# A change to a kernel

A Trainium2 kernel in raw Bass. Each change is traced through the code before it is run; then its result is given, and at the end why.

## The inputs

From the reference program:

~~~python
D_MODEL = 1024
BATCH = 1
SEQ = 256
DEPTH = 1
N_MOD = 6
EPS = 1e-6
GM_CHUNK = 128
GM_HEAD = 128
GM_GROUPS = D_MODEL // GM_HEAD
GM_WIDTH = GM_GROUPS * GM_HEAD
SSM_INNER = 2 * D_MODEL
SSM_HEAD_DIM = 64
SSM_HEADS = SSM_INNER // SSM_HEAD_DIM
SSM_GROUPS = 8
SSM_STATE = 128
SSM_CONV = 4
SSM_CHUNK = 128
CONV_DIM = SSM_INNER + 2 * SSM_GROUPS * SSM_STATE
D_FF = 4 * D_MODEL
IN_SIZES = (GM_WIDTH, GM_WIDTH, SSM_INNER, CONV_DIM, SSM_HEADS, D_MODEL, D_MODEL)
IN_WIDTH = sum(IN_SIZES)
DEPTH_2 = 2
N_MIXERS = 3
D_FF_2 = 2816
LN_EPS = 1e-5
DEEPNORM_ALPHA = (2 * DEPTH_2) ** 0.25
DEEPNORM_BETA = (8 * DEPTH_2) ** -0.25
A_HEADS = 8
A_HEAD_DIM = D_MODEL // A_HEADS
MOBA_BLOCK = 256
MOBA_TOPK = 3
MOBA_Q_CHUNK = 32
REL_BUCKETS = 32
REL_MAX_EXACT = REL_BUCKETS // 2
REL_MAX_DIST = 128
POOL_WINDOWS = (2, 4, 8, 16)
POOL_GROUP = D_MODEL // len(POOL_WINDOWS)
C_HEADS = 4
C_HEAD_DIM = D_MODEL // C_HEADS
C_CONV = 4
C_CHUNK = 64
_drawn_inputs = setup_inputs
def setup_inputs(seed=0):
    out = dict(first_inputs(seed))
    for name, value in second_inputs(seed + 1).items():
        if name != "x":
            out[name + "_2"] = value
    return out
def setup_inputs(seed=0):
    import zlib
    import numpy as np
    out = dict(_drawn_inputs(seed))
    spreads = {}
    factors = {'b_mod': 3.4,
     'gm_norm_w': 22.004,
     'gm_bs': 4.761,
     'conv_b': 8.0,
     'd_skip': 6.682,
     'ssm_norm_w': 6.571,
     'rel_bias_2': 4.799}
    for name, (base, spread) in spreads.items():
        noise = np.random.default_rng([zlib.crc32(name.encode()), seed]).standard_normal(out[name].shape)
        drawn = base * np.exp(spread * noise) if base else spread * noise
        out[name] = jnp.asarray(drawn.astype(out[name].dtype))
    for name, factor in factors.items():
        out[name] = (out[name] * factor).astype(out[name].dtype)
    return out
~~~

## The kernel

This version passes the check below. Parts that the changes do not touch are left out, as marked.

~~~python
import concourse.bass as bass
from concourse import mybir
from contextlib import ExitStack
F32 = mybir.dt.float32
F32R = mybir.dt.float32r
ACT = mybir.ActivationFunctionType
ALU = mybir.AluOpType
AX = mybir.AxisListType
P = 128
T = 256
TT = T // P
D = 1024
KD = D // P
CHUNK = 512
PANEL = 4 * CHUNK
BANKS = 4
# ... lines 17 to 63 left out
STAGES = (
# ... lines 65 to 68 left out
    ("pool_in", 8, 2, "keep"), ("pool_group", 2, 2, "scale"), ("pool_out", 8, 2, "deep"),
# ... lines 70 to 72 left out
NORMED = ("out", "ff2", "down0", "att_out", "down1", "down2", "pool_out", "down3")
SUMMED_AHEAD = tuple(n for n in NORMED if n not in ("out", "att_out", "pool_out"))
WIDE = ("ff1", "gu0", "gu1", "gu2", "gu3")
LONG = ("ff2", "down0", "down1", "down2", "down3")
COUNTED = {
    "activated": ("glu",),
    "multiplied": ("relu2", "glu"),
    "operand": ("relu2", "glu"),
}
URGENT = ("add1", "deep", "keep", "scale")
# ... lines 83 to 87 left out
def before(sem, stage):
    mixed = 4 if sem == "operand" else 0
# ... lines 90 to 97 left out
    for stage, g, p in DENSE[KD:]:
# ... lines 99 to 128 left out
def two_blocks(nc, panels, x_in, c_in, cols_in, heads_in, ws_in, bs_in, wdt_in, rel_in, onehot_in, inv_in,
               skew, cum_rows, out):
    ctx = ExitStack()
    with ctx:
# ... lines 133 to 138 left out
        XS = sb("XS", [P, KD, 2, T])
        st = sb("st", [P, 4, T])
        part = sb("part", [P, 2, T])
        ident = sb("ident", [P, P])
# ... lines 143 to 225 left out
        c_keep = sb("c_keep", [P, D], F32, inv_stack)
        inv_stack.close()
        second.close()
        banks = ctx.enter_context(nc.psum_tensor("banks", [P, 2 * BANKS, CHUNK], F32))
        def sem(name):
            return ctx.enter_context(nc.semaphore(name))
        loaded = [sem(f"panel_loaded_{r}") for r in range(RAW)]
        x_landed = [sem(f"x_landed_{b}") for b in range(4)]
        rows_landed = [sem(f"rows_landed_{r}") for r in range(ROW_SLOTS)]
        panel_hi, panel_lo, half_used = sem("panel_hi"), sem("panel_lo"), sem("half_used")
        taken, activated, multiplied = sem("banks_taken"), sem("activated"), sem("multiplied")
        operand_hi, operand_lo = sem("operand_hi"), sem("operand_lo")
        first_bank_done = sem("first_bank_done")
        half_taken = {name: sem(f"{name}_taken") for name in GROUP_ORDER}
        bank_done, bank_x = sem("bank_done"), sem("bank_x")
        act_step = sem("act_step")
        vec_step = sem("vec_step")
        S = {n: sem(n) for n in (
            "params_loaded c_loaded late_loaded consts_ready c_spread late_panel c_kept c_silu c_rowed c_moved scales_raised "
            "v_folded x_folded x_log rel_hi rel_split v_log mod_used mod_taken ws_loaded dt_got silu_done mix_sum "
            "norm_whole norm_squares stat_log mean_sum x_early squares stat_sums stat_var stat_root stat_mean norm_part norm_centred norm_y norm_hi norm_lo norm_x "
            "ident_r_ready "
            "sgu_vn sgu_vt sgu_vcopy sgu_mix sgu_y sgu_hi sgu_lo ws_masked "
# ... lines 249 to 255 stand in the diff
        block = ctx.enter_context(nc.Block())
        xb = XS[:, :, 0, :]
        sq = XS[:, :, 1, :]
        c_late = xbc[:, 16:20, :].rearrange("p b t -> p (b t)")
        causal = part[:, :, :].rearrange("p a t -> p (a t)")[:, 0:3 * P]
        ev8 = ev[:, :, :, :].rearrange("p a b t -> p (a b) t")
        def decay(n):
            flat = ev[:, :, :, :].rearrange("p a b t -> p (a b t)")
            return flat[:, n % 2 * 6 * P:(n % 2 + 1) * 6 * P]
        def output_bank(n):
            return 5 + 2 * (n % 2)
        def xdt(g, t):
            return XS[:, 4 + 2 * (g % 2) + t, 1, :]
        def stat_bank(stage):
            if stage in ("x", "v"):
                return {"x": 4, "v": 7}[stage]
            return BANKS * ((FIRST_GROUP[INDEX[stage] + 1] - 1) % 2)
        att_group = FIRST_GROUP[INDEX["att_out"]] % 2
        NEAR, FAR = BANKS * att_group, BANKS * (1 - att_group)
        def value_bank(g, t):
            return (NEAR, FAR + 2)[g] + t
        def score_bank(h):
            return FAR + h % 2
        def head_bank(h):
            return NEAR + (2 if h == HEADS - 1 else 3)
        def att_half(i):
            return FIRST_PANEL[INDEX["vals"]] + i // 2, i % 2
# ... lines 283 to 288 stand in the diff
            if not (isinstance(value, int) and value <= 0):
                eng.wait_ge(s, value)
        def groups(eng, s, body):
            n = STAGES[s][2]
            if n >= 4:
                with eng.Fori(0, n // 2) as turn:
                    body(2 * turn, 0, turn)
                    body(2 * turn + 1, 1, turn)
                if n % 2:
                    body(n - 1, 0, None)
            else:
                for g in range(n):
                    body(g, g % 2, None)
        def by_bank(s, g):
            return STAGES[s][0] in NORMED and isinstance(g, int) and g == STAGES[s][2] - 1
        def bank_count(s, b):
            return (BANKS - 1) * NORMED.index(STAGES[s][0]) + b + 1
        def split_slot(s, u, p):
            return (FIRST_PANEL[s] + 2 * u + p) % SPLIT
        def raw_turn(q):
            return (q + MODS) // RAW
        def ahead(s, g, u, turn, p):
            q = FIRST_PANEL[s] + 2 * g + p + SPLIT
            place = FIRST_PANEL[s] + 2 * u + p + SPLIT
# ... lines 313 to 324 left out
        def run(eng, s, split, take_up):
            kb, n, kind = STAGES[s][1:4]
            if kb == 8:
                def body(g, u, turn):
                    split(*ahead(s, g, u, turn, 0))
                    last = kind in URGENT and isinstance(g, int) and g == n - 1
                    if last and STAGES[s][0] in NORMED:
                        take_up(s, g, (FIRST_GROUP[s] + u) % 2)
                    elif last:
# ... lines 334 to 341 left out
            for q in range(FIRST_PANEL[s], FIRST_PANEL[s + 1]):
                a = q + SPLIT
                last = q == FIRST_PANEL[s + 1] - 1
                alone = last and STAGES[s][0] in NORMED
# ... lines 346 to 352 left out
        def split_after(split, stage_name, half):
            q = FIRST_PANEL[INDEX[stage_name] + 1] - 1 + SPLIT
# ... lines 355 to 357 left out
        def _(sp):
            sp.dma_start(c_one[:, :], c_in).then_inc(S["c_loaded"], 16)
            sp.dma_start(rel[0:32, :], rel_in).then_inc(S["rel_loaded"], 16)
            sp.dma_start(onehot[:, :], onehot_in).then_inc(S["rel_loaded"], 16)
            for b in range(0, KD, 2):
                sp.dma_start(xb[:, b:b + 2, :], x_in[:, b:b + 2, :]).then_inc(x_landed[b // 2], 16)
# ... lines 364 to 383 left out
            for g in range(4):
                sp.wait_ge(S["norm_x"], KD * 5 + 2 * (g + 1))
                two = slice(2 * g, 2 * g + 2)
                sp.dma_start(out[:, two, :], xb[:, two, :]).then_inc(S["x_stored"], 16)
            sp.wait_ge(S["x_stored"], 64)
        @block.gpsimd
        def _(pool):
            pool.memset(ident[:, :], 0.0).then_inc(S["consts_ready"], 1)
# ... lines 392 to 396 left out
            pool.affine_select(out=ident[:, :], in_=ident[:, :], compare_op=ALU.not_equal, fill=1.0,
# ... lines 398 to 401 left out
            pool.memset(rel[32:33, :], MASKED).then_inc(S["rel_masked"], 1)
# ... lines 403 to 405 left out
            pool.wait_ge(S["rev_copied"], 7)
            pool.wait_ge(S["rev_other"], 1)
            pool.dma_start(skew.rearrange("q (h t) -> q h t", t=BIAS_COLS), rev[:, :, :]).then_inc(S["rev_stored"], 16)
# ... lines 409 to 425 left out
            def gating(m):
                pool.wait_ge(S["y_skip"], m + 1)
                pool.tensor_tensor(xbc[:, m, :], xbc[:, m, :], z_t[:, m, :], ALU.mult).then_inc(S["y_gated"], 1)
# ... lines 429 to 431 left out
                pool.tensor_tensor(sq[:, m % 4, :], xbc[:, m, :], xbc[:, m, :], ALU.mult).then_inc(S["y_sq"], 1)
# ... lines 433 to 478 left out
            for h in range(HEADS):
                pool.dma_start(near[:, h, :], skewed[:, h * BIAS_COLS:h * BIAS_COLS + T]).then_inc(S["near_loaded"], 16)
            def add_first_group(n):
                k = n - 2
                done = BANKS * SUMMED_AHEAD.index(NORMED[k])
                pool.wait_ge(taken, FIRST_GROUP[INDEX[NORMED[k]]] + 1)
# ... lines 485 to 502 left out
            for i in range(6):
                if NORMED[i + 2] in SUMMED_AHEAD:
                    add_first_group(4 + i)
                if NORMED[i + 2] == "down2":
# ... lines 507 to 511 left out
                for m in range(KD if i < 5 else 0):
                    at = COLS["ln_b"] + KD * i + m
                    pool.tensor_scalar(xb[:, m, :], xb[:, m, :], cols[:, at:at + 1], None, ALU.add)\
                        .then_inc(S["norm_x"], 1)
        @block.tensor
        def _(pe):
            def products(group_u, q, panel_slot, operand, k, starts, stops, chunks=range(4), ready=None, rounded=None, each=None,
                         blocks=range(BANKS), wide=False):
                def wide_product(b, c):
                    bank, at, kk = banks[:, BANKS * group_u + b, :], c * CHUNK + b * P, k + c - chunks[0]
                    pe.matmul(bank, w_hi[:, panel_slot, at:at + P], operand[:, kk, :, :].rearrange("p a t -> p (a t)"),
                              start=starts and c == chunks[0], stop=False)
                    return pe.matmul(bank[:, 0:T], w_lo[:, panel_slot, at:at + P], operand[:, kk, 0, :], start=False,
                                     stop=stops and c == chunks[-1])
                def product(b, c):
# ... lines 527 to 533 left out
                    pe.matmul(acc, w_lo[:, panel_slot, at:at + P], operand[:, kk, 0, :],
                              start=starts and c == chunks[0], stop=False)
                    pe.matmul(acc, w_hi[:, panel_slot, at:at + P], operand[:, kk, 1, :], start=False, stop=False)
                    return pe.matmul(acc, w_hi[:, panel_slot, at:at + P], operand[:, kk, 0, :],
                                     start=False, stop=stops and c == chunks[-1])
                def whole_block(c):
# ... lines 540 to 543 left out
                    for acc, at in accs:
                        pe.matmul(acc, w_lo[:, panel_slot, at:at + P], operand[:, kk, 0, :],
                                  start=starts and c == chunks[0], stop=False)
                        pe.matmul(acc, w_hi[:, panel_slot, at:at + P], operand[:, kk, 0, :], start=False, stop=False)
                    ready(kk + 1)
                    for rest, (acc, at) in zip(rests, accs):
                        last = pe.matmul(rest, w_hi[:, panel_slot, at:at + P], operand[:, kk, 1, :], start=False,
                                         stop=stops and c == chunks[-1])
                    return last
                if each is not None:
                    pe.wait_ge(panel_lo, 2 * q + 1)
                    for b in blocks:
                        for c in range(4):
# ... lines 557 to 561 left out
                            elif c == 3:
# ... lines 563 to 581 left out
            def stage_k8(name, operand, ready=None, rounded=None):
                s = INDEX[name]
                def body(g, u, turn):
                    for p in range(2):
# ... lines 586 to 588 left out
                        if name == "pool_in" and g == 1 and p == 1:
                            products((FIRST_GROUP[s] + u) % 2, FIRST_PANEL[s] + 3, split_slot(s, u, p), operand, 4, False, True,
                                     each=S["pool_block"], blocks=POOL_BLOCKS)
                            continue
                        products((FIRST_GROUP[s] + u) % 2, FIRST_PANEL[s] + 2 * g + p, split_slot(s, u, p), operand, 4 * p,
# ... lines 594 to 609 left out
            def operand_of(name, blocks):
                return lambda k: pe.wait_ge(operand_lo, before("operand", INDEX[name]) + -(-k // blocks))
            def stage_long(name, operand, kb, ready):
                s = INDEX[name]
                for q in range(panels_of(STAGES[s])):
# ... lines 615 to 617 left out
                    for g, chunks in parts.items():
# ... lines 619 to 623 left out
                        products((FIRST_GROUP[s] + g) % 2, FIRST_PANEL[s] + q, (FIRST_PANEL[s] + q) % SPLIT, operand, k,
                                 k == 0, k + len(chunks) == kb, chunks=chunks,
                                 each=bank_done if k + len(chunks) == kb and by_bank(s, g) else None, wide=g == 0)
            def plan_half(q, half, operand, ready=None):
# ... lines 628 to 630 left out
                for h, bank in enumerate(PLAN_BANKS[stage, g]):
# ... lines 632 to 634 left out
                    for b in (2 * h, 2 * h + 1):
                        acc = banks[:, bank, b % 2 * T:b % 2 * T + T]
                        for c in (2 * half, 2 * half + 1):
# ... lines 638 to 641 left out
                            pe.matmul(acc, w_lo[:, q % SPLIT, at:at + P], operand[:, k, 0, :],
                                      start=p == 0 and c == 0 and b % 2 == 0, stop=False)
                            pe.matmul(acc, w_hi[:, q % SPLIT, at:at + P], operand[:, k, 1, :], start=False, stop=False)
                            last = pe.matmul(acc, w_hi[:, q % SPLIT, at:at + P], operand[:, k, 0, :], start=False,
# ... lines 646 to 649 left out
            def front_half(k, half):
                pe.wait_ge(panel_lo, 2 * k + half + 1)
                pe.wait_ge(S["norm_lo"], k + 1)
                if k == 0:
                    pe.wait_ge(S["rev_copied"], 7 if half else 2)
# ... lines 655 to 662 left out
            def stats(n, mean, stage=None):
                b = stat_bank(stage)
                if stage in NORMED:
                    k = NORMED.index(stage)
                    mean_at, square_at = banks[:, b, 0:T], banks[:, b + 1, 0:T]
# ... lines 668 to 672 left out
                    if mean:
                        if not late:
                            whole(mean_at, 0, True)
                        pe.matmul(mean_at, mean_w[:, :], xb[:, KD - 2, :], start=late, stop=False)
                        pe.wait_ge(taken, FIRST_GROUP[INDEX[stage] + 1])
                        last = pe.matmul(mean_at, mean_w[:, :], xb[:, KD - 1, :], start=False, stop=not late)
                        if not late:
                            last.then_inc(S["mean_sum"], 1)
                    if not late:
                        pe.wait_ge(S["norm_squares"], k + 1 - (k > NORMED.index("att_out")))
                        whole(square_at, 1, True)
                    if late:
                        pe.wait_ge(S["squares"], KD * n + KD - 1)
                        pe.matmul(square_at, mean_w[:, :], sq[:, KD - 2, :], start=True, stop=False)
                        whole(mean_at, 0, False).then_inc(S["mean_sum"], 1)
# ... lines 688 to 701 left out
            def busy_border(stage):
                k, bank = NORMED.index(stage) + 1, stat_bank(stage) + 3
# ... lines 704 to 710 left out
            def bias_rows(first, n):
                for h in range(first, first + n):
                    if h == 4:
                        pe.wait_ge(S["c_rowed"], 1)
                    if h in (5, 7):
                        pe.wait_ge(S["rev_copied"], h - 4)
                    if h == 6:
                        pe.wait_ge(S["rev_other"], 1)
                    to = banks[:, REV_BANK[h], :]
                    pe.matmul(to, rel_r[:, 0, h:h + 1].to_broadcast([33, P]), onehot_r[:, :], start=True, stop=False)
                    pe.matmul(to, rel_r[:, 1, h:h + 1].to_broadcast([33, P]), onehot_r[:, :], start=False, stop=True)\
                        .then_inc(S["rev_done"], 1)
# ... lines 723 to 752 left out
            def v_turned(j):
# ... lines 754 to 756 left out
                for m in (2 * j, 2 * j + 1):
                    for t in range(TT):
                        last = pe.transpose(banks[:, 5 + j % 3, (m % 2 * TT + t) * P:(m % 2 * TT + t + 1) * P],
                                            v_t[:, m, t * P:t * P + P], ident[:, :])
# ... lines 761 to 814 left out
            def scores_and_tokens(g):
# ... lines 816 to 822 left out
                for t in range(TT):
                    for m in range(2):
                        last = pe.transpose(banks[:, 4, (2 * t + m) * P:(2 * t + m + 1) * P],
                                            xbc[:, 2 * g + m, t * P:t * P + P], ident[:, :])
# ... lines 827 to 926 left out
            def att_transpose(h):
# ... lines 928 to 930 left out
                for n in range(3):
                    last = pe.transpose(banks[:, NEAR + 2, n * P:n * P + P], probs[:, h % 4, n * P:n * P + P], ident[:, :])
# ... lines 933 to 966 left out
                pe.wait_ge(taken, FIRST_GROUP[s] - 1 + n)
                pe.wait_ge(S["pool_lo"], n + 1)
                for b in POOL_BLOCKS if n else range(BANKS):
                    m = BANKS * (1 - n) + b
                    if n and b == 0:
                        pe.wait_ge(S["pool_lo"], 3)
                    for k in range(2):
                        at = (2 * n + b // 2) * CHUNK + k * T + (b % 2) * P
                        pair = PG[:, m // 2 * 2 + k, :, :]
                        acc = banks[:, pool_bank(n, b), 0:T]
                        pe.matmul(acc, w_lo[:, POOLED % SPLIT, at:at + P], pair[:, 0, :], start=k == 0, stop=False)
                        pe.matmul(acc, w_hi[:, POOLED % SPLIT, at:at + P], pair[:, 1, :], start=False, stop=False)
                        last = pe.matmul(acc, w_hi[:, POOLED % SPLIT, at:at + P], pair[:, 0, :],
                                         start=False, stop=k == 1)
                last.then_inc(half_used, 1)
            def pool_ready(k):
                n, b = (k - 1) // BANKS, (k - 1) % BANKS
                if b == BANKS - 1:
                    pe.wait_ge(taken, FIRST_GROUP[s] + n + 1)
                else:
                    pe.wait_ge(S["pool_y_lo"], (BANKS - 1) * n + b + 1)
            stage_k8("pool_out", H, pool_ready)
            stats(norm[0], True, "pool_out")
# ... lines 990 to 995 stand in the diff
                for half in halves:
                    if half == 0:
                        act.wait_ge(loaded[r], 16 * turn + 16)
                    need(act, half_used, 2 * (q - SPLIT if behind is None else behind) + half + 1)
                    w = slice(half * PANEL // 2, (half + 1) * PANEL // 2)
                    act.activation(w_hi[:, sl, w], raw[:, r, w], ACT.Copy).then_inc(panel_hi, 1)
            def square(s, g, b):
                if b < BANKS - 1:
                    act.wait_ge(bank_x, bank_count(s, b))
                else:
                    act.wait_ge(taken, FIRST_GROUP[s] + g + 1)
                act.activation(sq[:, BANKS * g + b, :], xb[:, BANKS * g + b, :], ACT.Square).then_inc(S["squares"], 1)
            def group_banks(G):
                return banks[:, BANKS * G:BANKS * G + BANKS, 0:T]
            def products_done(s, g):
                act.wait_ge(half_used, 2 * through(s, g))
            def stage(name, post):
                run(act, INDEX[name], split, post)
            def nothing(s, g, G):
                pass
            def keep_rest(s, g, G, to):
                products_done(s, g)
                act.activation(to, banks[:, BANKS * G:BANKS * G + BANKS, T:2 * T], ACT.Copy).then_inc(S["rest_kept"], 1)
            def round_into(dest, blocks=BANKS):
                view = dest[:, :, 0, :].rearrange("p (g b) t -> p g b t", b=blocks)
                def post(s, g, G):
                    act.wait_ge(multiplied, before("multiplied", s) + g + 1)
                    act.activation(view[:, g, :, :], ev[:, G, 0:blocks, :], ACT.Copy).then_inc(operand_hi, 1)
                return post
            def glu_post(s, g, G):
                need(act, operand_lo, before("operand", s) + g - 1)
# ... lines 1027 to 1029 left out
                round_into(HH, 2)(s, g, G)
            def relu2_post(s, g, G):
                need(act, operand_lo, before("operand", s) + g - 1)
                keep_rest(s, g, G, ev[:, G, :, :])
                round_into(HH)(s, g, G)
            def squares_post(s, g, G):
                if by_bank(s, g):
                    act.preload_act_table_set("natural_log_exp_and_others")
                    for b in range(BANKS):
                        if b == BANKS - 1 and STAGES[s][0] in SUMMED_AHEAD:
                            split_after(split, STAGES[s][0], 0)
                        square(s, g, b)
                    return
                act.wait_ge(taken, FIRST_GROUP[s] + g + 1)
                act.activation(by_group(sq)[:, g, :, :], by_group(xb)[:, g, :, :], ACT.Square)\
                    .then_inc(S["squares"], BANKS)
            act.wait_ge(S["tiny_set"], 2)
            def load_table(func):
                act.activation(tiny[:, 1:2], tiny[:, 0:1], func).then_inc(act_step, 1)
            def root(n):
                load_table(ACT.Sqrt)
                act.wait_ge(S["stat_var"], n + 1)
                act.activation(st[:, 1, :], st[:, 1, :], ACT.Sqrt).then_inc(S["stat_root"], 1)
# ... lines 1053 to 1059 stand in the diff
                    act.wait_ge(S["stat_var"], n + 1)
                    act.activation(st[:, 1, :], st[:, 1, :], ACT.Ln).then_inc(S["stat_log"], 1)
                    act.wait_ge(S["stat_log"], n - 3)
                else:
                    act.wait_ge(S["stat_sums"], n + 1)
                    act.activation(st[:, 1, :], banks[:, stat_bank(stage_name) + 1, 0:T], ACT.Ln, bias=tiny[:, 2:3])\
                        .then_inc(S["stat_var"], 1)
                    act.wait_ge(S["stat_var"], n + 1)
                act.activation(st[:, 2, :], st[:, 1, :], ACT.Exp, scale=-0.5).then_inc(S["stat_root"], 1)
            def norm_rounded(k, src, bias, stage_name):
                for m in range(KD):
                    act.wait_ge(S["norm_y"], KD * k + m + 1)
                    if bias is None:
                        ins = act.activation(H[:, m, 0, :], src[:, m, :], ACT.Copy)
                    else:
                        ins = act.activation(H[:, m, 0, :], src[:, m, :], ACT.Identity, bias=bias[:, m:m + 1])
                    ins.then_inc(S["norm_hi"], 1)
                    if m == 3:
                        split_after(split, stage_name, 1)
            def rev_copy(h):
                act.wait_ge(S["rev_done"], h + 1)
                act.activation(rev[:, h, :], banks[:, REV_BANK[h], :], ACT.Copy).then_inc(S["rev_copied"], 1)
            def x_square(b):
                act.wait_ge(x_landed[b // 2], 16)
                act.activation(sq[:, b:b + 2, :], xb[:, b:b + 2, :], ACT.Square).then_inc(S["squares"], 2)
# ... lines 1085 to 1095 left out
            act.activation(st[:, 1, :], st[:, 1, :], ACT.Ln).then_inc(S["x_log"], 1)
            act.wait_ge(S["x_log"], 1)
            act.activation(st[:, 2, :], st[:, 1, :], ACT.Exp, scale=-0.5).then_inc(S["stat_root"], 1)
# ... lines 1099 to 1117 left out
            act.activation(ident_r[:, :], ident[:, :], ACT.Copy).then_inc(S["ident_r_ready"], 1)
            act.wait_ge(S["late_loaded"], 32)
            act.activation(wdt_r[:, :, 0, :], wdt[:, :, :], ACT.Copy).then_inc(S["wdt_hi"], 1)
            def bank_ready(stage, g, h):
                if stage in ("v", "u"):
                    act.wait_ge(half_used, 2 * KD - (stage == "v"))
                elif h == 0:
# ... lines 1125 to 1127 left out
            def evict(dest, func, stage, g, h, scale=1.0):
                bank_ready(stage, g, h)
                at = BANKS * g + 2 * h
                act.activation(dest[:, at:at + 2, :].rearrange("p b t -> p (b t)"), banks[:, PLAN_BANKS[stage, g][h], :],
                               func, scale=scale).then_inc(half_taken[stage], 1)
            def v_squares(g, h):
                act.wait_ge(half_taken["v"], taken_count("v", g, h))
                at = BANKS * g + 2 * h
                act.activation(sq[:, at:at + 2, :], v_t[:, at:at + 2, :], ACT.Square).then_inc(S["squares"], 2)
            def first_taps(g, h):
# ... lines 1138 to 1140 left out
                for b in (2 * h, 2 * h + 1):
                    m = BANKS * g + b
                    w, c0 = COLS["conv_w"] + CONV * m + CONV - 1, COLS["conv_b"] + m
                    act.activation(ev[:, n % 2, b, :], banks[:, PLAN_BANKS["xbc", g][h], b % 2 * T:b % 2 * T + T],
                                   ACT.Identity, bias=cols[:, c0:c0 + 1], scale=cols[:, w:w + 1])\
# ... lines 1146 to 1150 left out
            def copy_turned(j):
                act.wait_ge(S["sgu_vt"], j + 1)
                act.activation(v_nat[:, 2 * j:2 * j + 2, :, :].rearrange("p m t d -> p (m t d)"),
                               banks[:, 5 + j % 3, :], ACT.Copy).then_inc(S["sgu_vcopy"], 1)
            def sgu_rounded(j):
                act.wait_ge(S["sgu_y"], j + 1)
                act.activation(YA[:, 2 * j:2 * j + 2, 0, :], u_t[:, 2 * j:2 * j + 2, :], ACT.Copy).then_inc(S["sgu_hi"], 1)
            def logs_and_roots():
# ... lines 1159 to 1163 left out
                act.activation(st[:, 1, :], st[:, 1, :], ACT.Ln).then_inc(S["v_log"], 1)
                act.wait_ge(S["v_log"], 1)
                act.activation(st[:, 2, :], st[:, 1, :], ACT.Exp, scale=-0.5).then_inc(S["stat_root"], 1)
# ... lines 1167 to 1169 left out
            def decay_gaps(n):
                act.wait_ge(rows_landed[n % ROW_SLOTS], 16 * (n // ROW_SLOTS) + 16)
                for r in range(2):
                    h = 2 * n + r
                    for t, (at, size) in enumerate(((0, T), (T, P))):
                        gaps = rows[:, n % ROW_SLOTS, 3 * P * r + at:3 * P * r + at + size]
                        act.activation(gaps, gaps, ACT.Relu, bias=dtv[:, 4, t, h:h + 1], scale=-1.0)\
                            .then_inc(S["decay_gaps"], 1)
            owed = None
            for q in range(KD - SPLIT, FILL):
# ... lines 1180 to 1187 left out
                if n == 15:
                    act.wait_ge(S["cum_done"], 1)
                    act.activation(cum_row[:, :], banks[0:32, 6, 0:3 * P], ACT.Copy).then_inc(S["cum_copied"], 1)
                for half in range(2):
# ... lines 1192 to 1196 left out
                    if ends and name == "z":
                        if g == 0 and half == 0:
                            act.wait_ge(S["rev_stored"], 16)
# ... lines 1200 to 1229 left out
            def decays(n):
# ... lines 1231 to 1235 left out
                act.activation(decay(n), rows[:, n % ROW_SLOTS, :], ACT.Exp, scale=-1.0).then_inc(S["exp_done"], 1)
            def y_roots(first, count):
# ... lines 1238 to 1241 left out
                act.activation(st[:, at:at + count, :], st[:, at:at + count, :], ACT.Ln).then_inc(S["y_log"], count)
                act.wait_ge(S["y_log"], first + count)
                act.activation(st[:, at:at + count, :], st[:, at:at + count, :], ACT.Exp, scale=-0.5)\
                    .then_inc(S["y_root"], count)
            def y_hi(g):
                act.wait_ge(S["y_f"], 2 * (g + 1))
                act.activation(YB[:, 2 * g:2 * g + 2, 0, :], xbc[:, 2 * g:2 * g + 2, :], ACT.Copy).then_inc(S["y_hi"], 1)
# ... lines 1249 to 1254 left out
            for n in range(PAIRS):
# ... lines 1256 to 1263 left out
                elif n + 1 < PAIRS:
# ... lines 1265 to 1281 left out
            for q in range(AT["branch_ssm", 0, 0], len(DENSE)):
# ... lines 1283 to 1286 left out
                for half in range(2):
                    if p == 3:
                        view = MX[:, BANKS * g + 2 * half:BANKS * g + 2 * half + 2, 0, :]
                        act.wait_ge(S["mix_sum"], 2 * g + half + 1)
                        act.activation(view, ev8[:, BANKS * g + 2 * half:BANKS * g + 2 * half + 2, :], ACT.Copy, scale=0.5)\
# ... lines 1292 to 1303 left out
            norm_rounded(2, xb, None, "ff2")
            norms = [3]
            def layer_norm(stage_name, last=False):
                border_root(norms[0] + 1, True, stage_name)
                at = COLS["ln_b"] + KD * (norms[0] - 3)
                if not last:
                    norm_rounded(norms[0], xb, cols[:, at:at + KD], stage_name)
                else:
                    for m in range(KD):
                        act.wait_ge(S["norm_y"], KD * norms[0] + m + 1)
                        act.activation(xb[:, m, :], xb[:, m, :], ACT.Identity, bias=cols[:, at + m:at + m + 1])\
# ... lines 1315 to 1330 left out
            def probs_turned(h):
# ... lines 1332 to 1334 left out
                act.activation(probs_t[:, h % 4, :], banks[:, NEAR + 2, 0:3 * P], ACT.Copy).then_inc(S["pt_copied"], 1)
            def head_rounded(h):
                act.wait_ge(S["o_done"], h + 1)
                act.activation(AO[:, h, 0, :], banks[:, head_bank(h), 0:T], ACT.Copy).then_inc(S["o_hi"], 1)
            for i in range(14):
# ... lines 1340 to 1343 left out
                if i in (3, 7):
                    for t in range(TT):
                        act.activation(v_tok[:, t, i // 4 * CHUNK:i // 4 * CHUNK + CHUNK], banks[:, value_bank(i // 4, t), :],
                                       ACT.Copy).then_inc(S["v_copied"], 1)
# ... lines 1348 to 1351 left out
            for b in range(BANKS):
# ... lines 1353 to 1356 left out
                act.activation(sq[:, b, :], xb[:, b, :], ACT.Square).then_inc(S["squares"], 1)
# ... lines 1358 to 1364 left out
            def pool_kept():
                s = INDEX["pool_in"]
                products_done(s, 0)
                act.activation(pu[:, BANKS:KD, PAD:], group_banks(FIRST_GROUP[s] % 2), ACT.Copy).then_inc(taken, 1)
            def pool_pair_kept(w):
# ... lines 1370 to 1375 left out
                act.activation(pu[:, 2 * w:2 * w + 2, PAD:], banks[:, bank:bank + 2, 0:T], ACT.Copy)\
                    .then_inc(S["pool_kept"] if w else taken, 1)
            def pool_rounded(n):
                b = (slice(BANKS, KD), slice(2, 4), slice(0, 2))[n]
                act.wait_ge(S["pool_f"], n + 1)
                act.activation(PG[:, b, 0, :], pooled[:, b, :], ACT.Copy).then_inc(S["pool_hi"], 1)
            def pool_scaled(n):
                act.wait_ge(half_used, 2 * POOLED + n + 1)
                for b in range(BANKS):
                    at = COLS["pool_scale"] + BANKS * (1 - n) + b
                    act.activation(H[:, BANKS * n + b, 0, :], banks[:, pool_bank(n, b), 0:T], ACT.Copy,
                                   scale=cols[:, at:at + 1]).then_inc(S["pool_y_hi"], 1)
# ... lines 1388 to 1407 left out
        def _(vec):
# ... lines 1409 to 1440 left out
            def both_parts(s, g, G, to):
                vec.wait_ge(S["rest_kept"], wide_before(s) + g + 1)
                vec.tensor_tensor(to, group_banks(G), to, ALU.add).then_inc(taken, 1)
            def keep_post(dest):
                def post(s, g, G):
                    products_done(s, g)
                    vec.tensor_copy(by_group(dest[:, :, :])[:, g, :, :], group_banks(G)).then_inc(taken, 1)
                return post
            def lo_into(dest, blocks=BANKS):
                view = dest.rearrange("p (g b) a t -> p g b a t", b=blocks)
                def post(s, g, G):
                    vec.wait_ge(operand_hi, before("operand", s) + g + 1)
# ... lines 1453 to 1455 left out
            def glu_post(s, g, G):
                both_parts(s, g, G, ev[:, G, :, :])
                vec.wait_ge(activated, before("activated", s) + g + 1)
                vec.scalar_tensor_tensor(ev[:, G, 0:2, :], ev[:, G, 0:2, :], 0.5, ev[:, G, 2:BANKS, :], ALU.mult, ALU.mult)\
                    .then_inc(multiplied, 1)
                lo_into(HH[:, 0:22, :, :], 2)(s, g, G)
            def relu2_post(s, g, G):
                both_parts(s, g, G, ev[:, G, :, :])
                vec.wait_ge(taken, FIRST_GROUP[s] + g + 1)
                vec.scalar_tensor_tensor(ev[:, G, :, :], ev[:, G, :, :], 0.0, ev[:, G, :, :], ALU.max, ALU.mult)\
                    .then_inc(multiplied, 1)
                lo_into(HH[:, :, :, :])(s, g, G)
            def deep_x(m, e):
                return vec.scalar_tensor_tensor(xb[:, m, :], xb[:, m, :], ALPHA, e, ALU.mult, ALU.add)
            def added_x(m, e):
                return vec.tensor_tensor(xb[:, m, :], xb[:, m, :], e, ALU.add)
            def gated_x(col):
                def new_x(m, e):
                    return vec.scalar_tensor_tensor(xb[:, m, :], e, mod[:, col + m:col + m + 1], xb[:, m, :],
                                                    ALU.mult, ALU.add)
                return new_x
            def add_block(name, m):
                k = NORMED.index(name)
# ... lines 1479 to 1486 left out
            def add_square(name):
                k = NORMED.index(name)
# ... lines 1489 to 1507 left out
            def stage_x(name, new_x, biased=0, more_x=None, own_split=None):
                def take_up(s, g, G):
# ... lines 1510 to 1512 left out
                        last_group(name, g, G, new_x)
                        if name in SUMMED_AHEAD:
                            split_after(split, name, 0)
                        else:
                            split_half(FIRST_PANEL[s + 1], 1)
                        return
                    products_done(s, g)
                    if name in LONG:
                        for b in range(BANKS):
                            new_x(BANKS * g + b, banks[:, BANKS * G + b, 0:T]).then_inc(S["x_first"], 1)
                        for b in range(BANKS):
                            vec.wait_ge(S["x_first"], BANKS * LONG.index(name) + b + 1)
                            last = more_x(BANKS * g + b, banks[:, BANKS * G + b, T:2 * T])
                    else:
                        for b in range(BANKS):
                            last = new_x(BANKS * g + b, banks[:, BANKS * G + b, 0:T])
                    last.then_inc(taken, 1)
                    if name not in SUMMED_AHEAD:
                        for m in (1, 2, 3):
                            add_block(name, m)
                run(vec, INDEX[name], own_split or (split if name in SUMMED_AHEAD else split_but_last(name)), take_up)
            def centred(stage, m):
                vec.tensor_tensor(xb[:, m, :], xb[:, m, :], banks[:, stat_bank(stage), 0:T], ALU.subtract)\
# ... lines 1536 to 1544 stand in the diff
                    step(vec.scalar_tensor_tensor(st[:, 1, :], banks[:, b + 1, 0:T], eps, st[:, 3, :], ALU.add, ALU.subtract))
                    vec.tensor_scalar(st[:, 1, :], st[:, 1, :], eps, None, ALU.max).then_inc(S["stat_var"], 1)
                else:
                    vec.tensor_scalar(st[:, 1, :], banks[:, b, T:2 * T], eps, None, ALU.add).then_inc(S["stat_var"], 1)
            def inverse_root(n):
                vec.wait_ge(S["stat_root"], n + 1)
# ... lines 1551 to 1559 stand in the diff
                    if bias is None:
                        ins = vec.tensor_tensor(H[:, m, 1, :], dest[:, m, :], H[:, m, 0, :], ALU.subtract)
                    else:
                        ins = vec.scalar_tensor_tensor(H[:, m, 1, :], dest[:, m, :], bias[:, m:m + 1], H[:, m, 0, :],
                                                       ALU.add, ALU.subtract)
                    ins.then_inc(S["norm_lo"], 1)
                if mean:
                    centred(stage_name, 2)
                    centred(stage_name, 3)
                vec.wait_ge(S["stat_root"], k + 2)
                for m in range(KD + 1):
                    if m == 5 or m == 3 and stage_name not in SUMMED_AHEAD:
# ... lines 1572 to 1578 stand in the diff
                    if m > 1 and operand:
                        lo(m - 1)
            def mod_panel(n, between=None):
                pair = (KD + n, n) if n < KD else (2 * n, 2 * n + 1)
                if n < MODS_IN_GATES:
                    q = PLAN.index(("mod", n, 0))
                    vec.wait_ge(loaded[q % RAW], 16 * (q // RAW) + 16)
                    panel, by = raw[:, q % RAW, :], c_row[:, :]
                else:
                    vec.wait_ge(S["late_panel"], 16 * (n - MODS_IN_GATES + 1))
                    vec.wait_ge(S["c_kept"], 1)
                    panel, by = late_w[:, :], c_keep[:, :]
                for c, m in enumerate(pair):
                    weights = panel[:, c * D:c * D + D]
                    if n == 0 and c == 1:
                        between()
                    last = vec.scalar_tensor_tensor(weights, weights, 1.0, by, ALU.mult, ALU.mult,
                                                    accum_out=mod[:, m:m + 1])
                last.then_inc(S["mod_used"], 1)
                vec.wait_ge(S["mod_used"], n + 1)
                at = COLS["b_mod"]
                both = slice(n, KD + n + 1, KD) if n < KD else slice(2 * n, 2 * n + 2)
                vec.tensor_tensor(mod[:, both], mod[:, both], cols[:, at:at + 48][:, both], ALU.add).then_inc(S["mod_taken"], 1)
            def x_scaled(m):
                vec.scalar_tensor_tensor(ev8[:, m, :], xb[:, m, :], mod[:, KD + m:KD + m + 1], st[:, 2, :], ALU.mult,
                                         ALU.mult).then_inc(S["norm_y"], 1)
# ... lines 1605 to 1610 left out
            vec.wait_ge(S["rel_loaded"], 32)
            vec.wait_ge(S["rel_masked"], 1)
# ... lines 1613 to 1618 left out
            vec.wait_ge(S["rev_done"], 2)
            vec.tensor_copy(rev[:, 1, :], banks[:, REV_BANK[1], :]).then_inc(S["rev_other"], 1)
# ... lines 1621 to 1645 left out
            def dt_argument():
# ... lines 1647 to 1651 left out
                vec.scalar_tensor_tensor(scratch, y_v, -1.0, y_v, ALU.mult, ALU.min).then_inc(S["dt_y"], 1)
# ... lines 1653 to 1657 left out
            def dt_and_a():
# ... lines 1659 to 1661 left out
                vec.scalar_tensor_tensor(a_v, dt_v, -1.0, ea[:, :].unsqueeze(1).to_broadcast([P, TT, 32]),
                                         ALU.mult, ALU.mult).then_inc(S["dt_a"], 1)
            def running_sums():
                vec.wait_ge(S["cum_done"], 1)
                vec.tensor_scalar(run_sum, banks[:, 5, 0:64].rearrange("p (t h) -> p t h", t=TT), 1.0, None, ALU.mult)\
                    .then_inc(S["cum_got"], 1)
            def v_normed():
                vec.wait_ge(S["stat_root"], 2)
                for m in range(KD):
                    at = COLS["gm_norm"] + m
                    vec.scalar_tensor_tensor(v_t[:, m, :], v_t[:, m, :], cols[:, at:at + 1], st[:, 2, :], ALU.mult,
                                             ALU.mult).then_inc(S["sgu_vn"], 1)
            def sgu_gated(j):
# ... lines 1675 to 1677 left out
                vec.tensor_tensor(u_t[:, two, :], mixed, u_t[:, two, :], ALU.mult).then_inc(S["sgu_y"], 1)
# ... lines 1679 to 1682 left out
            def other_taps(g, h):
                n = GROUP_ORDER["xbc"].index(g)
                bank = PLAN_BANKS["xbc", g][h]
                for tap in range(CONV - 2, -1, -1):
# ... lines 1687 to 1691 left out
                    for b in (2 * h, 2 * h + 1):
                        w = COLS["conv_w"] + CONV * (BANKS * g + b) + tap
                        last = vec.scalar_tensor_tensor(ev[:, n % 2, b, back:T], banks[:, bank, b % 2 * T:b % 2 * T + T - back],
                                                        cols[:, w:w + 1], ev[:, n % 2, b, back:T], ALU.mult, ALU.add)
# ... lines 1696 to 1732 left out
            def decayed_scores(n):
# ... lines 1734 to 1736 left out
                vec.tensor_tensor(two, two, cb[:, n // 2 % 2, :].unsqueeze(1).to_broadcast([P, 2, 3 * P]),
                                  ALU.mult).then_inc(S["m_done"], 1)
            def causal_scores(g):
# ... lines 1740 to 1742 left out
                vec.tensor_tensor(cb[:, g % 2, :], banks[:, 6, 0:3 * P], causal, ALU.mult).then_inc(S["cb_copied"], 1)
            def tokens_times_dt(g):
# ... lines 1745 to 1747 left out
                for t in range(TT):
                    vec.tensor_tensor(xdt(g, t).rearrange("p (h d) -> p h d", h=4),
                                      banks[:, 4, t * T:t * T + T].rearrange("p (h d) -> p h d", h=4),
                                      dtv[:, 2, t, 4 * g:4 * g + 4].unsqueeze(2).to_broadcast([P, 4, HP]),
                                      ALU.mult).then_inc(S["xdt_done"], 1)
            def skip(m):
                at = COLS["d_skip"] + m
                vec.wait_ge(S["y_done"], m + 1)
                vec.scalar_tensor_tensor(xbc[:, m, :], xbc[:, m, :], cols[:, at:at + 1], banks[:, output_bank(m), 0:T],
                                         ALU.mult, ALU.add).then_inc(S["y_skip"], 1)
            def y_variance(g):
# ... lines 1759 to 1761 left out
                vec.tensor_scalar(st[:, g % 4, :], banks[:, 3, 0:T], EPS, None, ALU.add).then_inc(S["y_var"], 1)
            def y_normed(g):
                vec.wait_ge(S["y_root"], g + 1)
                for m in (2 * g, 2 * g + 1):
                    at = COLS["ssm_norm"] + m
                    vec.scalar_tensor_tensor(xbc[:, m, :], xbc[:, m, :], cols[:, at:at + 1], st[:, g % 4, :],
                                             ALU.mult, ALU.mult).then_inc(S["y_f"], 1)
# ... lines 1769 to 1775 left out
            def gate_times(g, h):
# ... lines 1777 to 1779 left out
                vec.scalar_tensor_tensor(gate_a[:, two, :], gate_a[:, two, :], 1.0, half_banks("branch_gm", g, h),
                                         ALU.add, ALU.mult).then_inc(half_taken["branch_gm"], 1)
            def mixed(g, h):
# ... lines 1783 to 1785 left out
                vec.scalar_tensor_tensor(ev8[:, two, :], gate_b[:, two, :], 1.0, half_banks("branch_ssm", g, h),
                                         ALU.add, ALU.mult).then_inc(half_taken["branch_ssm"], 1)
                vec.wait_ge(half_taken["branch_ssm"], 2 * g + h + 1)
                vec.tensor_tensor(ev8[:, two, :], ev8[:, two, :], gate_a[:, two, :], ALU.add).then_inc(S["mix_sum"], 1)
            def mixed_rest(g, h):
                two = slice(BANKS * g + 2 * h, BANKS * g + 2 * h + 2)
                vec.wait_ge(operand_hi, 2 * g + h + 1)
                vec.scalar_tensor_tensor(MX[:, two, 1, :], ev8[:, two, :], 0.5, MX[:, two, 0, :], ALU.mult, ALU.subtract)\
# ... lines 1794 to 1852 left out
            apply_norm(2, xb, cols[:, COLS["final"]:COLS["final"] + KD], None, "ff2")
            norms = [3]
            def layer_norm(stage_name, i, last=False):
                k = norms[0]
                at = KD * i
                variance(k + 1, True, LN_EPS, stage_name)
                apply_norm(k, xb, cols[:, COLS["ln_g"] + at:COLS["ln_g"] + at + KD],
                           cols[:, COLS["ln_b"] + at:COLS["ln_b"] + at + KD], stage_name, True, not last)
# ... lines 1861 to 1867 left out
            vec.wait_ge(S["near_loaded"], 16 * HEADS)
            def biased_scores(h):
# ... lines 1870 to 1873 left out
                vec.scalar_tensor_tensor(pr[:, 0:P], b[:, 0:P], SCALE, near[:, h, P:T], ALU.mult, ALU.add)\
                    .then_inc(S["s_biased"], 1)
                vec.scalar_tensor_tensor(pr[:, P:3 * P], b[:, P:3 * P], SCALE, near[:, h, :], ALU.mult, ALU.add)\
# ... lines 1877 to 1881 left out
                vec.tensor_scalar(sm[:, h, 2:4], sm[:, h, 0:2], -1.0, None, ALU.mult).then_inc(S["s_max"], 1)
            def normed_probs(h):
# ... lines 1884 to 1886 left out
                vec.tensor_scalar(pr[:, 0:P], pr[:, 0:P], sm[:, h, 6:7], None, ALU.mult)
                vec.tensor_scalar(pr[:, P:3 * P], pr[:, P:3 * P], sm[:, h, 7:8], None, ALU.mult).then_inc(S["p_norm"], 1)
# ... lines 1889 to 1922 left out
            def pool_means(*pairs):
                edge = max(WINDOWS)
                vec.wait_ge(S["inv_loaded"], 16)
                for w in pairs:
                    b, sums = slice(2 * w, 2 * w + 2), pw[:, LEVEL[w]:LEVEL[w] + 2, PAD:]
                    mark(vec.tensor_tensor(pooled[:, b, 0:edge], sums[:, :, 0:edge],
                                           inv[:, w, :].unsqueeze(1).to_broadcast([P, 2, edge]), ALU.mult))
                    step(vec.scalar_tensor_tensor(pooled[:, b, edge:T], sums[:, :, edge:T], 1.0 / WINDOWS[w],
                                                  pu[:, b, PAD + edge:], ALU.mult, ALU.subtract))
# ... lines 1932 to 1938 left out
            def pool_scaled(n):
                for b in range(BANKS):
                    at = COLS["pool_scale"] + BANKS * (1 - n) + b
                    vec.wait_ge(S["pool_y_hi"], BANKS * n + b + 1)
                    vec.scalar_tensor_tensor(H[:, BANKS * n + b, 1, :], banks[:, pool_bank(n, b), 0:T], cols[:, at:at + 1],
                                             H[:, BANKS * n + b, 0, :], ALU.mult, ALU.subtract)\
# ... lines 1945 to 2050 left out
~~~

## The check

Each version is built for the chip and then run in the instruction-level simulator with its race detector on. The run must end, and the outputs must be finite and agree with the reference within bounds. A version can fail by a data race, a semaphore race, a deadlock, NaN or inf, wrong values, a read of memory that it has not written, or a refusal by the build. The simulator fills memory that was never written with NaN and refuses most reads of bytes that still belong to an earlier tile. The race detector takes semaphore waits and drains, with what follows from them, as order. Queue order serves between TensorE's matmuls and transposes, except in the row-tile case below; on another engine it does not order a compute instruction's write after an earlier compute instruction's read, whatever the distance. It also counts as data races, when nothing orders them, two engines on one PSUM bank and 32-partition quadrant, reads included; two matmuls from different row tiles of one tiling mode into one bank and quadrant; and two Pool instructions in which different Q7 cores both read or both write the same 16 partitions, the cores being counted from each operand's start partition. A wait on an engine's compute instruction covers its earlier compute instructions. Most reads of SBUF or PSUM bytes last written under another tensor's name are refused, padding included.

## Change 1, to the kernel above

~~~diff
--- before.py
+++ after.py
@@ -249,7 +249,7 @@
             "wdt_hi wdt_lo dt_raw dt_y dt_exp dt_one dt_ln dt_ea dt_a bs_clear bs_rounded bs_split y_log cum_done cum_got cum_copied cum_stored decay_gaps "
             "cb_done cb_copied xt_done xdt_done exp_done causal_clear causal_set m_done y_done y_skip "
             "y_gated y_sq y_added y_sums y_var y_root y_f y_hi y_lo "
-            "rest_kept x_first rel_loaded rel_masked rev_done rev_copied rev_other rev_stored near_loaded "
+            "rest_kept mean_kept tail_centred x_first rel_loaded rel_masked rev_done rev_copied rev_other rev_stored near_loaded "
             "conv_first conv_tap tiny_set v_copied s_done s_biased s_max p_exp p_norm "
             "pt_done pt_copied o_done o_hi o_lo "
             "pool_hi pool_lo pool_f pads_clear pool_block pool_kept pool_y_hi pool_y_lo inv_loaded x_stored").split()}
@@ -283,6 +283,8 @@
         POOLED = FIRST_PANEL[INDEX["pool_group"]]
         def pool_bank(n, b):
             return BANKS * ((FIRST_GROUP[INDEX["pool_group"]] + n) % 2) + b
+        def tail_bank(m):
+            return banks[:, BANKS - stat_bank(NORMED[-1]) + m - BANKS, 0:T]
         def by_group(t):
             return t.rearrange("p (g b) t -> p g b t", b=BANKS)
         def need(eng, s, value):
@@ -990,6 +992,10 @@
             busy_border("pool_out")
             norm[0] += 1
             feed_forward(3)
+            pe.wait_ge(S["mean_kept"], 1)
+            for m in range(BANKS, KD):
+                pe.matmul(tail_bank(m), ident[:, :], xb[:, m, :], start=True, stop=False)
+                pe.matmul(tail_bank(m), ident[:, :], st[:, 0, :], start=False, stop=True).then_inc(S["tail_centred"], 1)
         @block.scalar
         def _(act):
             def split(q, r, sl, turn, behind=None, halves=(0, 1)):
@@ -1053,7 +1059,12 @@
             def border_root(n, mean, stage_name):
                 if mean:
                     act.wait_ge(S["mean_sum"], n - 3)
-                    act.activation(st[:, 3, :], banks[:, stat_bank(stage_name), 0:T], ACT.Square).then_inc(S["stat_mean"], 1)
+                    mean_at = banks[:, stat_bank(stage_name), 0:T]
+                    if stage_name == NORMED[-1]:
+                        act.activation(st[:, 0, :], mean_at, ACT.Copy, scale=-1.0).then_inc(S["mean_kept"], 1)
+                        act.wait_ge(S["mean_kept"], 1)
+                        mean_at = st[:, 0, :]
+                    act.activation(st[:, 3, :], mean_at, ACT.Square).then_inc(S["stat_mean"], 1)
                 if stage_name not in SUMMED_AHEAD:
                     split_after(split, stage_name, 0)
                 if mean:
@@ -1536,9 +1547,13 @@
                     .then_inc(S["norm_centred"], 1)
             def variance(n, mean, eps, stage=None):
                 if mean:
-                    vec.wait_ge(S["stat_mean"], n - 3)
+                    if stage == NORMED[-1]:
+                        vec.wait_ge(S["mean_kept"], 1)
+                    else:
+                        vec.wait_ge(S["stat_mean"], n - 3)
                     centred(stage, 0)
                     centred(stage, 1)
+                    vec.wait_ge(S["stat_mean"], n - 3)
                 vec.wait_ge(S["stat_sums"], n + 1)
                 b = stat_bank(stage)
                 if mean:
@@ -1551,9 +1566,12 @@
                 step(vec.reciprocal(st[:, 2, :], st[:, 1, :]))
             def apply_norm(k, dest, scale, bias, stage_name, mean=False, operand=True):
                 def scaled(m):
-                    if mean:
+                    from_bank = not operand and m >= BANKS
+                    if from_bank:
+                        vec.wait_ge(S["tail_centred"], m - BANKS + 1)
+                    elif mean:
                         vec.wait_ge(S["norm_centred"], KD * (k - 3) + m + 1)
-                    vec.scalar_tensor_tensor(dest[:, m, :], xb[:, m, :], scale[:, m:m + 1], st[:, 2, :], ALU.mult,
+                    vec.scalar_tensor_tensor(dest[:, m, :], tail_bank(m) if from_bank else xb[:, m, :], scale[:, m:m + 1], st[:, 2, :], ALU.mult,
                                              ALU.mult).then_inc(S["norm_y"], 1)
                 def lo(m):
                     vec.wait_ge(S["norm_hi"], KD * k + m + 1)
@@ -1572,7 +1590,7 @@
                         split_after(split, stage_name, m // 2 - 1)
                     if m < KD:
                         scaled(m)
-                    if mean and m + 4 < KD:
+                    if mean and operand and m + 4 < KD:
                         centred(stage_name, m + 4)
                     if m == 0 and operand:
                         lo(0)
~~~

### Trace

1. Hunks in order.
 - Names: adds semaphores `mean_kept`, `tail_centred`.
 - `tail_bank(m)`: a [P, T] view of a PSUM bank, m = 4..7.
 - PE end: eight matmuls reading `ident`, `xb[:, 4..7]`, `st[:, 0, :]`, writing the tail banks.
 - `border_root`: for `NORMED[-1]` (down3), ACT copies the negated mean into `st[:, 0, :]` and squares from there.
 - `variance`: for down3, Vector's first two `centred` calls wait on `mean_kept`; the `stat_mean` wait stands after them.
 - `scaled(m)`: with `not operand and m >= 4` it waits on `tail_centred` and reads PSUM.
 - Loop: `centred(m + 4)` only with `operand`.

2. Bank arithmetic. `banks[:, BANKS - stat_bank(NORMED[-1]) + m - BANKS, 0:T]`, with `stat_bank` equal to `BANKS * ((FIRST_GROUP[INDEX[stage] + 1] - 1) % 2)`, so 0 or 4. For 0: m=4 gives 4, m=7 gives 7. For 4: m=4 gives 0, m=7 gives 3. Neither leaves 0..7, and both are the group opposite the statistics banks b and b+1. `busy_border` uses `stat_bank(stage) + 3`, which for down3 is also in the statistics half. The view is 256 fp32, 1 KiB, inside one bank.

3. Are the tail banks free when PE writes them? They held down3's group 0 (two groups of four blocks, last group in the statistics half). Vector reads group 0 in `new_x(... banks[..., 0:T])` and `more_x(... T:2 * T)`, ending in `last.then_inc(taken, 1)`. In `stats`, PE executes `pe.wait_ge(taken, FIRST_GROUP[INDEX[stage] + 1])` before the last mean block, so all groups through down3 have been taken. The tail matmuls come later on PE, after `feed_forward(3)`. Earlier users of those banks are covered by the same cumulative count. The call of `stats` for down3 is in left-out lines; ACT's down3 wait on `mean_sum` needs it. That closes the bank reuse.

4. Accumulation. For each m, `start=True, stop=False`, then `start=False, stop=True` into the same 256 columns. The Trainium skill's PSUM page says the first clears the bank's written bits and overwrites, and the second adds where the bit is set. Each m has a bank of its own, so no group's start clears another's. Result: xb[m] + (-mean). The identity is symmetric, so ident.T @ x = x. Sign: `scale=-1.0` on ACT Copy, as wanted.

5. Operands. `ident`, `XS` and `st` are created by the same form of `sb(...)` with no dtype given; `ident` also serves transposes of `v_t`. Stationary [128,128], moving [128,256], output fp32 of 256 columns: legal for TensorE. `ident` is still in use in `att_transpose`, late in the kernel, and it is allocated beside `XS` and `st`, so its bytes are not in the overlaid stack as far as printed. PE has used it many times, so its Pool writes are already ordered with PE.

6. Who writes `st[:, 0, :]`? ACT's Copy, incrementing `mean_kept` to 1. PE waits `mean_kept` >= 1; ACT itself waits for it before the Square reads. Among the earlier readers, `y_normed` reads `st[:, g % 4, :]` on Vector in the SSM part, long before, with `y_f`, `operand` and `taken` chains in between. Later printed norms write slots 1, 2 and 3, not 0. So no write overlaps the Copy, and no later write runs against PE's read.

7. Do ACT and Vector meet on the mean bank? Before, Vector's `centred` waited `stat_mean`, after ACT's only read of that bank. Now ACT's only read of the bank is the Copy, because `mean_at = st[:, 0, :]` replaces the source before Square. Vector waits `mean_kept`, so Copy has finished. Square reads SBUF while Vector reads PSUM. PE at that time writes the squares in b+1, or the opposite half: other banks. `mean_sum` is on the last mean matmul in the printed `not late` branch. No conflict there.

8. Does Vector's earlier start write `xb` too soon? `centred(0)` writes xb[0]. Readers: ACT squares (earlier on ACT, covered by a wait on ACT's Copy), and Pool's group-0 work, whose sum PE consumed in the mean matmuls (done at `mean_sum`). The late square matmuls read `sq`, not `xb`. Moving from `stat_mean` to `mean_kept` removes only the Square, which reads no `xb`. For n of other stages the first wait remains `stat_mean`, and the second is a satisfied repeat.

9. `variance` then reads `st[:, 3, :]`. Is Square complete? `vec.wait_ge(S["stat_mean"], n - 3)` stands before it in every mean case. Good; the counter still gains one per norm.

10. Loop of the last `apply_norm`. `centred` 2 and 3 run before the root wait; 0 and 1 ran in `variance`. m=0..3: `norm_centred` >= KD*(k-3)+m+1. Earlier mean norms gave 8 each, the last gives 4, enough for m=3. m=4: `tail_centred` >= 1; m=7: >= 4. PE increments it four times, once per second matmul, in order m=4..7. The lost four increments of `norm_centred` would matter only to a later norm; this is the last one. m=8: `m < KD` fails and `lo` needs `operand`. Other printed calls keep `operand` true: "ff2" by default, earlier layers by `not last`.

11. Write after read on xb[4..7]. `scaled(4)` writes `dest[:, 4, :]`, which is xb[4], after `tail_centred` >= 1, the completion of PE's matmuls for m=4, whose first read xb[4]. Completion of the second covers the first. No `centred(4)` now writes xb[4], so the matmul sees uncentred x: subtracted once, not twice. Are the values of xb[4..7] final for PE? They fed the mean matmuls PE already issued, with `taken` covering the last block, so no new ordering is needed.

12. The new Vector operand: in0 in PSUM, scalar column and `st[:, 2, :]` in SBUF, output SBUF. One tensor input from PSUM is legal by the PSUM page. While Vector reads bank m, PE may write m+1: another bank. ACT touches none of the four.

13. Progress. PE's tail waits on `mean_kept`; ACT issues that after `mean_sum`, which PE raised in `stats`. PE's `stat_sums` also precedes the tail in its queue, so Vector's variance and ACT's root do not depend on the tail. Then Vector waits `tail_centred`, ACT waits `norm_y`, and the stores wait `norm_x`. No cycle. Each new semaphore has one incrementing engine. The printed names come to about 120 in `S` plus the separate ones.

14. Weighing. Numerically the tail goes through fp32 identity products, and 0 times a finite neighbour adds nothing. No fault was found. The riskiest new access is PE's overwrite of the opposite banks and its read of xb[4..7] before Vector's in-place write; `pe.wait_ge(taken, FIRST_GROUP[INDEX[stage] + 1])` closes the first and `vec.wait_ge(S["tail_centred"], m - BANKS + 1)` the second. The forecast is a pass, with the residual risk in left-out lines of `stats` and `feed_forward`.

Verdict before the run: it passes the check (chance of passing: 89 in 100).

### Result

The version passed the check.

## Why change 1 passed

A near version failed with a data race:

~~~text
PsumBankConflict: PSUM bank conflict (core 0): DVE READ(banks) and the earlier Activation READ(banks) both use PSUM bank 4, partitions 0-31, and nothing orders them: the earlier instruction is Activation instruction #1020 and engine DVE is only synchronized with Activation instructions through #1019.
Prior Instruction I-11706 : ACT Activation out=[dt.float32@st_set:[[1024, 128], [1, 256]]] in=[dt.float32@banks_set+2048:[[4096, 128], [1, 256]], 0, -1, 0] func=ActivationFunctionType.Copy  update:S[mean_kept]++1
[cut]
~~~

From that version to this one:

~~~diff
--- before.py
+++ after.py
@@ -1060,8 +1060,10 @@
                 if mean:
                     act.wait_ge(S["mean_sum"], n - 3)
-                    act.activation(st[:, 3, :], banks[:, stat_bank(stage_name), 0:T], ACT.Square).then_inc(S["stat_mean"], 1)
-                if stage_name == NORMED[-1]:
-                    act.activation(st[:, 0, :], banks[:, stat_bank(stage_name), 0:T], ACT.Copy, scale=-1.0)\
-                        .then_inc(S["mean_kept"], 1)
+                    mean_at = banks[:, stat_bank(stage_name), 0:T]
+                    if stage_name == NORMED[-1]:
+                        act.activation(st[:, 0, :], mean_at, ACT.Copy, scale=-1.0).then_inc(S["mean_kept"], 1)
+                        act.wait_ge(S["mean_kept"], 1)
+                        mean_at = st[:, 0, :]
+                    act.activation(st[:, 3, :], mean_at, ACT.Square).then_inc(S["stat_mean"], 1)
                 if stage_name not in SUMMED_AHEAD:
                     split_after(split, stage_name, 0)
@@ -1546,7 +1548,11 @@
             def variance(n, mean, eps, stage=None):
                 if mean:
-                    vec.wait_ge(S["stat_mean"], n - 3)
+                    if stage == NORMED[-1]:
+                        vec.wait_ge(S["mean_kept"], 1)
+                    else:
+                        vec.wait_ge(S["stat_mean"], n - 3)
                     centred(stage, 0)
                     centred(stage, 1)
+                    vec.wait_ge(S["stat_mean"], n - 3)
                 vec.wait_ge(S["stat_sums"], n + 1)
                 b = stat_bank(stage)
~~~

The delicate place is the mean's PSUM bank, which both ACT and Vector read. In the near version ACT read it twice: first the Square, which raised `stat_mean`, then `act.activation(st[:, 0, :], banks[:, stat_bank(stage_name), 0:T], ACT.Copy, scale=-1.0)`, which raised `mean_kept`. Vector waited only for `stat_mean`, so its mean subtraction could read the bank beside the Copy.

The message names that Copy (`update:S[mean_kept]++1`, I-11706) as Activation instruction #1020, with DVE synchronized only through #1019, likely the Square. The DVE side is only `READ(banks)` in the message, likely `centred(stage, 0)`.

The rule comes from the message and from the Trainium skill's PSUM page alike: two engines on one bank and quadrant conflict, reads included.

This version makes the Copy ACT's only read of the bank, because `mean_at = st[:, 0, :]` sends the Square to SBUF, and `vec.wait_ge(S["mean_kept"], 1)` precedes `centred`. The second `vec.wait_ge(S["stat_mean"], n - 3)` keeps the read of `st[:, 3, :]` behind the Square. In other stages the Square remains ACT's only printed read of the mean there, so `stat_mean` suffices.

On a chip. No chip run of this version is shown, and a pass in the simulator leaves that open.

The trace in hindsight. The forecast was right. Step 7 decided it: it found that ACT's one remaining read of the mean bank is the Copy and that Vector waits for that Copy. Step 9 closed the later read of `st[:, 3, :]`. 

Step 3 rested on the left-out call of `stats` for down3. Step 6 spoke of slot 0 only as far as printed, and steps 5 and 14 likewise leaned on unprinted lines. The pass settles those doubts for the checker only.

To carry over. When a change adds a second reader of a PSUM bank on one engine, check that the other engine's wait covers the last of that engine's reads, not just the first, since reads alone collide.
